# A change to a kernel

A Trainium2 kernel in raw Bass. Each change is traced through the code before it is run; then its result is given, and at the end why.

## The inputs

From the reference program:

~~~python
D_MODEL = 1024
BATCH = 1
SEQ = 512
DEPTH = 1
DEC_BATCH = 8
DEC_SEQ = 1
PAST_LEN = 2048
PAGE_SIZE = 128
HEAD_DIM = 64
N_HEADS = D_MODEL // HEAD_DIM
N_KV = 4
HPG = N_HEADS // N_KV
CMP_STRIDE = 16
CMP_BLOCK = 2 * CMP_STRIDE
CMP_HIDDEN = HEAD_DIM
SEL_BLOCK = 64
N_SELECT = 16
WINDOW = 512
Q_BLOCK = 128
S5_WIDTH = D_MODEL // 2
S5_CH = 16
S5_GROUPS = S5_WIDTH // S5_CH
S5_STATE = 64
D_FF = 4 * D_MODEL
D_Q = N_HEADS * HEAD_DIM
D_KV = N_KV * HEAD_DIM
D_IN = D_Q + 6 * D_KV + 3 * N_HEADS + S5_WIDTH + 2 * D_MODEL
SPLITS = [D_Q, D_Q + 6 * D_KV, D_Q + 6 * D_KV + 3 * N_HEADS, D_Q + 6 * D_KV + 3 * N_HEADS + S5_WIDTH]
EPS = 1e-6
NEG = -1e30
FORCE = 1e4
WIN_CACHE = min(WINDOW, PAST_LEN)
N_PAGES = PAST_LEN // PAGE_SIZE
N_PHYS = DEC_BATCH * N_PAGES + max(1, (DEC_BATCH * N_PAGES) // 4)
kernel_name = 'nsa_s5_gated_hybrid_step'
~~~

The reference program's inputs, by name, type and shape:

~~~text
x_prompt: float32 [1, 512, 1024]
x_sample: float32 [8, 1, 1024]
cache_kv_cmp: float32 [160, 128, 2, 4, 64]
cache_kv_slc: float32 [160, 128, 2, 4, 64]
state_kv_win: float32 [8, 512, 2, 4, 64]
state_s5: float32 [8, 32, 64, 2]
page_table: int32 [8, 16]
norm_mix_pre: float32 [1024]
norm_mix_post: float32 [1024]
norm_mlp_pre: float32 [1024]
norm_mlp_post: float32 [1024]
w_in: float32 [1024, 5168]
cmp_pe_k: float32 [32, 64]
cmp_w1_k: float32 [32, 64, 64]
cmp_w2_k: float32 [64, 64]
cmp_pe_v: float32 [32, 64]
cmp_w1_v: float32 [32, 64, 64]
cmp_w2_v: float32 [64, 64]
s5_a_re: float32 [32, 64]
s5_a_im: float32 [32, 64]
s5_log_dt: float32 [32]
s5_b_re: float32 [32, 64, 16]
s5_b_im: float32 [32, 64, 16]
s5_c_re: float32 [32, 16, 64]
s5_c_im: float32 [32, 16, 64]
s5_d: float32 [512]
s5_w_glu: float32 [512, 512]
s5_b_glu: float32 [512]
w_branch_nsa: float32 [1024, 1024]
w_branch_s5: float32 [512, 1024]
w_out: float32 [1024, 1024]
w_mlp_up: float32 [1024, 4096]
w_mlp_down: float32 [4096, 1024]
~~~

## The kernel

This version passes the check below. Parts that the changes do not touch are left out, as marked.

~~~python
from contextlib import ExitStack
import numpy as np
import concourse.bass as bass
from concourse import mybir
ALU = mybir.AluOpType
ACT = mybir.ActivationFunctionType
AX = mybir.AxisListType.X
F32 = mybir.dt.float32
BF16 = mybir.dt.bfloat16
I32 = mybir.dt.int32
P = 128
D = 1024
KD = D // P
T = 512
TT = T // P
NB = 8
NT = T + NB
# ... lines 18 to 22 left out
NH = NG * HPG
KVW = 2 * NG * DH
STRIDE = 16
NCH = N_PAGES * PAGE // STRIDE
NC = NCH - 1
NCP = T // STRIDE - 1
# ... lines 29 to 32 left out
G5, N5, C5 = 32, 64, 16
NST = G5 // 2
TAU = 4
NK = T // TAU
NCOL = NK + NB
UCW = NK + 2 * NB
# ... lines 39 to 45 left out
C_GN = C_KV + 3 * KVW
C_U = C_GN + 3 * NH
# ... lines 48 to 119 left out
def projection_units():
    u_tiles = [("gemm", ("win", (C_U, 512)), m, P, ("u", m)) for m in range(4)]
    rest = []
    prev = None
    for c in range(3):
        for m in range(4):
            rest.append(("gemm", ("win", (C_KV + KVW * c, 512)), m, P, ("kv", c, m)))
            if prev is not None:
                rest.append(("tr", *prev))
            prev = (c, m)
    rest.append(("tr", *prev))
# ... lines 131 to 152 stand in the diff
        def sb(name, shape, dt=F32):
            return ctx.enter_context(nc.sbuf_tensor(name, shape, dt))
        def sem(name):
            return ctx.enter_context(nc.semaphore(name))
# ... lines 157 to 161 left out
        QO = sb("QO", [P, 2 * KD * NT])
        KVU = sb("KVU", [P, 12 * NT])
        kvs = sb("kvs", [NB, 3 * KVW])
        R = sb("R", [P, 17920])
# ... lines 166 to 171 left out
        uT = KVU[:, 8 * NT:12 * NT].rearrange("p (k t) -> p k t", t=NT)
# ... lines 173 to 200 left out
        pmx = tiny(4)
        PS = ctx.enter_context(nc.psum_tensor("PS", [P, 8, 512], F32))
# ... lines 203 to 209 stand in the diff
        par_in = sem("par_in")
        nat_ready = sem("nat_ready")
# ... lines 212 to 223 left out
        zero_ready = sem("zero_ready")
# ... lines 225 to 230 left out
        pair_full = sem("pair_full")
        pair_free = sem("pair_free")
# ... lines 233 to 236 left out
        bb_ready = sem("bb_ready")
# ... lines 238 to 240 left out
        chunks_ready = sem("chunks_ready")
# ... lines 242 to 244 left out
        gp_ready = sem("gp_ready")
        tables_done = sem("tables_done")
        out_ready = sem("out_ready")
        lag_ready = sem("lag_ready")
# ... lines 249 to 254 left out
        w1_in = sem("w1_in")
# ... lines 256 to 326 left out
        ET = R[:, 0:4096].rearrange("p (r i c) -> p r i c", r=2, i=NST)
        GP = R[:, 4096:8192].rearrange("p (r i c) -> p r i c", r=2, i=NST)
        TO5 = R[:, 8192:10240].rearrange("p (i c) -> p i c", i=NST)
        FP = R[:, 10240:14336].rearrange("p (r i c) -> p r i c", r=2, i=NST)
        TAB = R[:, 10240:14336].rearrange("p (r i t) -> p r i t", r=2, i=NST)
        C0P = R[:, 14336:15360].rearrange("p (r i c) -> p r i c", r=2, i=NST)
# ... lines 333 to 337 left out
        UC = QO[:, KD * NT:KD * NT + NST * UCW].rearrange("p (i k) -> p i k", i=NST)
        KPS = QO[:, 6464:6976].rearrange("p (i c) -> p i c", i=NST)
        DI = QO[:, 6976:7488].rearrange("p (i c) -> p i c", i=NST)
# ... lines 341 to 343 left out
        nat = QO[0:NST, 3120:3504].rearrange("p (k c) -> p k c", k=3)
        ldt2 = QO[0:NST, 3504:3506]
# ... lines 346 to 351 left out
        W5 = [QO[:, c:c + T] for c in (1040, 1552, 3104, 3616)]
        EXT = (PS[:, 6, :], W5[0])
        BAS = KVU[:, 4 * NT:4 * NT + 2048].rearrange("p (r i t) -> p r i t", r=2, i=NST)
        st0 = KVU[:, 0:256]
        zst = QO[:, 2064:2064 + 2 * NT].rearrange("p (s t) -> p s t", s=2)
        kst = QO[:, 0:1024].rearrange("p (s t c) -> p s t c", s=2, t=TT)
# ... lines 358 to 368 stand in the diff
        QP = R[:, 9824:10336].rearrange("p (q b c) -> p q b c", q=2, b=NB)
# ... lines 370 to 477 left out
        CW = [(0, NB, 0, kind) for kind in range(2)]
# ... lines 479 to 511 left out
        def _(sp):
            sp.dma_start(consts[:, 0:P], a["consts"][:, 0:P]).then_inc(consts_in, 16)
            for t in range(TT):
                sp.dma_start(xtm[:, t, :], a["x_prompt"][0, P * t:P * t + P, :]).then_inc(x_in[t], 16)
            sp.dma_start(xtm[0:NB, TT, :], a["x_sample"].rearrange("b o d -> (b o) d")).then_inc(x_in[TT], 16)
# ... lines 517 to 523 stand in the diff
                sp.dma_start(bglu[:, :], a["s5_b_glu"].rearrange("(k p) -> p k", p=P),
                             allow_slow_non_contiguous=True).then_inc(vec_in, 16)
                sp.dma_start(pages[:, :], a["page_table"].rearrange("b (o n) -> o (b n)", o=1).to_broadcast(
                    [P, NB * N_PAGES])).then_inc(pages_in, 16)
            def state_load():
                sp.wait_ge(xn_ready, TT + 1)
                sp.dma_start(st0, a["state_s5"].rearrange("b (i g) n r -> (b i) (g n r)", g=2)).then_inc(h0_in, 16)
            wq = a["w_in"].rearrange("(k p) c -> p k c", p=P)
            slc = a["cache_kv_slc"].rearrange("n t k g d -> n t (k g d)")
            def compression_weights():
                sp.wait_ge(ends_full, 4)
                for k, kv in enumerate("kv"):
                    w1 = a[f"cmp_w1_{kv}"].rearrange("(f q s) (e i) h -> f q i (s e) h", f=2, q=4, e=2)
                    pe_ = a[f"cmp_pe_{kv}"].rearrange("(f q s) (e i) -> q i f (s e)", f=2, q=4, e=2)
                    for q in range(4):
                        for f in range(2):
                            col = 64 * (f ^ k)
# ... lines 541 to 547 stand in the diff
                if count == 0:
                    continue
                if n >= NS:
                    sp.wait_ge(slab_used, n - NS + 1)
                S = slab(n)
                done = slab_in[n % NS]
                if kind == "win":
# ... lines 555 to 561 left out
                elif kind == "q":
                    dst = S.rearrange("p (k h j d) -> p k h j d", k=KD, h=HPG, j=2)
                    for j in range(2):
                        for h in range(HPG):
                            c0 = ((2 * arg[0] + j) * HPG + h) * DH
                            sp.dma_start(dst[:, :, h, j, :], wq[:, :, c0:c0 + DH]).then_inc(done, 16)
                elif kind == "cmp":
                    for s_ in kv_store:
                        sp.wait_ge(s_, 16)
# ... lines 571 to 573 left out
                elif kind == "winrows":
                    kv, bh = arg
                    dst = S.rearrange("p (b g c) -> p b g c", b=4, g=4)
                    for b4 in range(4):
                        src = a["state_kv_win"][4 * bh + b4 if kv else 2 * b4 + bh].rearrange("(g t) k x d -> t k g (x d)", t=P)[:, kv]
                        sp.dma_start(dst[:, b4], src).then_inc(done, 16)
                elif kind in ("kpage", "vpage"):
                    sp.wait_ge(pages_in, 16)
                    kv = int(kind == "vpage")
                    dst = S.rearrange("p (x c) -> p x c", x=16)
                    for x in range(0, 16, 1 + (kind == "kpage")):
                        at = slab_page(arg, x, kind == "kpage")
                        v = sp.value_load(pages[0:1, at:at + 1], min_val=0, max_val=N_PHYS - 1)
                        sp.dma_start(dst[:, x, :], slc[bass.DynSlice(v, 1)].rearrange("o t c -> (o t) c")
                                     [:, 256 * kv:256 * kv + 256]).then_inc(done, 16)
# ... lines 589 to 591 left out
                elif kind == "gate":
                    dst = S.rearrange("p (w k c) -> p w k c", w=2, c=2 * P)
                    for w in range(2):
                        c0 = C_GM + w * D + 2 * P * arg[0]
                        sp.dma_start(dst[:, w], wq[:, :, c0:c0 + 2 * P]).then_inc(done, 16)
# ... lines 597 to 620 left out
        N_PAR = 3
        NORM_UNITS = [(t, half) for t in range(5) for half in range(2)]
        @block.gpsimd
        def _(pool):
            n_ch = [0]
            def link(ins):
                n_ch[0] += 1
# ... lines 628 to 643 stand in the diff
                nc.gpsimd.tensor_tensor(tp0, xi, xi, ALU.mult)
                link(nc.gpsimd.tensor_tensor(tp1, xr, xi, ALU.mult))
# ... lines 646 to 657 left out
            for to in upw:
                square(to, of)
                pool.sem_inc(power_ready, 1)
# ... lines 661 to 667 stand in the diff
                nc.gpsimd.tensor_tensor(gwk[:, 1], CT5[:, 1], AI, ALU.mult)
                nc.gpsimd.tensor_tensor(gwk[:, 2], CT5[:, 0], AI, ALU.mult)
                link(nc.gpsimd.tensor_tensor(gwk[:, 3], CT5[:, 1], AR, ALU.mult))
                for r, op in ((0, ALU.add), (1, ALU.subtract)):
                    for g in range(2):
                        rows, col = slice(64 * g, 64 * g + 64), 32 * k + 16 * g
# ... lines 674 to 676 left out
            pool.sem_inc(gp_ready, 1)
# ... lines 678 to 680 left out
            for n, (kind, arg, _, count) in enumerate(PLAN):
# ... lines 682 to 684 left out
                if kind == "cmp":
                    b, half = arg
                    for c in range(2):
                        pool.indirect_dma_start(
                            slab(n)[:, 2048 * c:2048 * c + 2048], None, cmp_rows, bass.IndirectOffsetOnAxis(
                                ap=row_cmp[:, 4 * b + 2 * half + c:4 * b + 2 * half + c + 1], axis=0)).then_inc(rows_in[n % NS], 16)
# ... lines 691 to 733 left out
        def _(act):
            n_ch = [0]
            def link(ins):
                n_ch[0] += 1
                ins.then_inc(act_ch, 1)
                act.wait_ge(act_ch, n_ch[0])
            def root(c0, c1, rows):
                return nc.scalar.activation(ssq[0:rows, c0:c1], ssq[0:rows, c0:c1], ACT.Sqrt, scale=1.0 / D,
                                            bias=epsb[0:rows, :])
            def rms(src, junk_, ready):
                for t, r in enumerate(ROWS):
                    ready(t)
                    link(nc.scalar.activation(junk_[0:r, :], src[0:r, t, :], ACT.Square,
                                              accum_out=ssq[0:r, t:t + 1]))
                    root(t, t + 1, r).then_inc(root_ready, 1)
# ... lines 749 to 754 stand in the diff
            rms(xtm, junk, lambda t: act.wait_ge(x_in[t], 16))
# ... lines 756 to 759 left out
            for r, name in enumerate(("s5_c_re", "s5_c_im")):
# ... lines 761 to 777 stand in the diff
                    for row in range(TAU - lag):
                        ins = nc.scalar.activation(
                            TO5[32 * row:32 * row + 32, :, 32 * (row + lag):32 * (row + lag) + 32],
                            KPS[32 * (TAU - 1 - lag):32 * (TAU - lag)], ACT.Copy)
                ins.then_inc(toe_ready, 1)
            nkv = 0
            for u, unit in enumerate(UNITS):
                act.wait_ge(pair_full, u + 1)
                kind = unit[0]
                pr = pair(u)
                if kind == "gemm" and unit[4][0] != "gn":
                    to = unit[4]
                    scale = 1.0
                    if to[0] == "u":
                        dst = uT[:, to[1], :]
                    elif to[0] == "q":
# ... lines 794 to 797 left out
                                act.wait_ge(s_, 16 * len(KV_TILES) // 4)
# ... lines 799 to 804 stand in the diff
                    ins = nc.scalar.activation(halves(dst), pr[:, :, 0:HALF], ACT.Copy, scale=scale)
                elif kind == "gemm":
                    nc.scalar.activation(gsT[:, 0:HALF], pr[0:3 * NH, 0, 0:HALF], ACT.Sigmoid)
                    nc.scalar.activation(gsT[:, HALF:T], pr[0:3 * NH, 1, 0:T - HALF], ACT.Sigmoid)
                    ins = nc.scalar.activation(gsTs[0:3 * NH, :], pr[0:3 * NH, 1, T - HALF:HALF], ACT.Sigmoid)
                elif kind == "tr":
                    c, m = unit[1:]
# ... lines 812 to 818 left out
                    nc.scalar.activation(dst, pr[:, 0, :].rearrange("p (t c) -> p t c", t=TT),
                                         ACT.Copy).then_inc(pair_free, 1)
                    act.wait_ge(pair_free, u + 1)
# ... lines 822 to 826 left out
                elif kind == "trg":
                    nc.scalar.activation(gs8[0:NB, :], pr[0:NB, 1, 0:3 * NH], ACT.Copy)
                    ins = nc.scalar.activation(gtm[:, :, :],
# ... lines 830 to 837 stand in the diff
                        act.wait_ge(zero_ready, 2)
                    src = pr[:, 0, :].rearrange("p (i g c) -> p g i c", g=2, c=C5)
                    for g in range(2):
                        rows = slice(64 * g, 64 * g + 64)
                        nc.scalar.activation(C0P[rows, r, :, 16 * g:16 * g + 16], src[rows, g], ACT.Copy,
                                             scale=-1.0 if r else 1.0)
                        ins = nc.scalar.activation(CT5[rows, r], src[rows, g], ACT.Copy, scale=-1.0 if r else 1.0)
                elif kind == "kk":
                    ins = nc.scalar.activation(KPS, pr[:, 0, :].rearrange("p (i c) -> p i c", i=NST), ACT.Copy)
                elif kind == "y":
                    ii = unit[1]
                    rows = slice(32 * ii, 32 * ii + 32)
                    src = pr[:, :, 0:2 * NCOL].rearrange("p h (m k) -> p h m k", m=2)
                    for tau in range(TAU):
                        nc.scalar.activation(uT[rows, :, tau:T:TAU].rearrange("p (h m) k -> p h m k", h=2),
                                             src[32 * tau:32 * tau + 32, :, :, NB:NCOL], ACT.Gelu_apprx_tanh)
                    ins = nc.scalar.activation(uT[rows, :, T:NT].rearrange("p (h m) b -> p h m b", h=2),
                                               src[0:32, :, :, 0:NB], ACT.Gelu_apprx_tanh)
                elif kind == "h0":
                    ins = nc.scalar.activation(h0T, pr[:, 0, 0:256].rearrange("p (r b i) -> p r b i", r=2, i=NST),
                                               ACT.Copy)
# ... lines 859 to 868 stand in the diff
                nc.scalar.activation(STS[:, :, r], PS[:, 4, P * r:P * r + P], ACT.Copy)
                ins = nc.scalar.activation(STP[:, :, r], PS[0:NST, 5, P * r:P * r + P], ACT.Copy)
# ... lines 871 to 881 left out
            def xt_evac(r, w):
# ... lines 883 to 886 left out
                nc.scalar.activation(XT[:, r % 8, 0:w], PS[:, bank, 0:w], ACT.Copy).then_inc(xt_ready, 1)
            def gelu(k, b):
# ... lines 889 to 892 left out
                nc.scalar.activation(GEL[:, 0:w], PRE[:, 0:w], ACT.Gelu_apprx_tanh).then_inc(gelu_ready, 1)
# ... lines 894 to 928 left out
            for n in range(NTK + 3):
# ... lines 930 to 939 left out
                if 2 <= n <= NTK + 1:
# ... lines 941 to 945 left out
                    nc.scalar.activation(blocks(m, PTP[:, m % 2, 0, :], P * (t + 1)),
                                         blocks(m, PS[:, 5, :], P * (t + 1)), ACT.Copy).then_inc(at_a, 1)
                if n >= 3 and TASKS[n - 3][3] == 1:
                    act.wait_ge(ao_full, n - 2)
                    nx = TASKS[n - 3][4]
                    nc.scalar.activation(out_block(n - 3), PS[:, 7, 0:P * nx].rearrange("p (x c) -> p x c", x=nx),
                                         ACT.Copy).then_inc(ao_free, 1)
            act.wait_ge(ao_free, NTK // 2)
            for m in range(4):
                u = U_GLU + m
                act.wait_ge(pair_full, u + 1)
                nc.scalar.activation(halves(sgl[:, m, :]), pair(u)[:, :, 0:HALF], ACT.Sigmoid,
                                     bias=bglu[:, m:m + 1]).then_inc(pair_free, 1)
# ... lines 959 to 975 left out
            for w in range(len(SU)):
# ... lines 977 to 980 left out
                for i, to in ((1, q1), (2, p5)):
                    act.wait_ge(pr_full, 7 * w + i)
                    nc.scalar.activation(to, product_of(w, i), ACT.Copy).then_inc(pr_copied, 1)
# ... lines 984 to 1011 left out
        def _(dve):
            n_ch = [0]
            def link(ins):
                n_ch[0] += 1
                ins.then_inc(dve_ch, 1)
                dve.wait_ge(dve_ch, n_ch[0])
            V = nc.vector
# ... lines 1019 to 1024 stand in the diff
                        dve.wait_ge(xnt_full, v + 1)
                        V.tensor_tensor(hT[:, 4 * half:4 * half + 4, P * t:P * t + w],
                                        PS[:, 4 + v % 4, 0:4 * w].rearrange("p (k c) -> p k c", k=4),
                                        gains[:, 4 * half:4 * half + 4].unsqueeze(2).to_broadcast([P, 4, w]),
# ... lines 1029 to 1031 left out
                for t, r in enumerate(ROWS):
# ... lines 1033 to 1036 left out
                    if t >= 2:
                        dve.wait_ge(xnt_full, first + 2 * (t - 1))
                    V.tensor_scalar(dst[0:r, t % 2, :], src[0:r, t, :], rstd[0:r, t:t + 1], None,
                                    ALU.mult).then_inc(xn_ready, 1)
# ... lines 1041 to 1049 stand in the diff
            V.tensor_tensor(mag, are, dt, ALU.mult)
            link(V.tensor_tensor(ang, aim, dt, ALU.mult))
            link(V.tensor_scalar(s5t, ang, 1.0 / TWO_PI, None, ALU.mult))
            link(V.tensor_scalar(s5t, s5t, RND, RND, ALU.add, ALU.subtract))
# ... lines 1054 to 1060 stand in the diff
            link(V.tensor_scalar(cs, s5t, -2.0, 1.0, ALU.mult, ALU.add))
            link(V.tensor_tensor(abr, mag, cs, ALU.mult))
# ... lines 1063 to 1087 left out
            dve.wait_ge(zero_ready, 1)
            for tau in range(TAU):
# ... lines 1090 to 1094 left out
                for r, op in ((0, ALU.subtract), (1, ALU.add)):
                    for g in range(2):
                        rows, col = slice(64 * g, 64 * g + 64), 32 * tau + 16 * g
                        ins = V.tensor_tensor(FP[rows, r, :, col:col + C5], bwk[rows, 2 * r], bwk[rows, 2 * r + 1], op)
                link(ins)
            dve.sem_inc(bb_ready, 1)
# ... lines 1101 to 1117 left out
            V.tensor_copy(BAS[:, 0, :, 1:2], upw[1][0].unsqueeze(2))
            link(V.tensor_copy(BAS[:, 1, :, 1:2], upw[1][1].unsqueeze(2)))
            for lev, m in enumerate((2, 4, 8, 16, 32)):
                dve.wait_ge(power_ready, lev + 3)
                u_r, u_i = (x.unsqueeze(2).to_broadcast([P, NST, m]) for x in upw[lev + 2])
# ... lines 1123 to 1128 stand in the diff
            for half in range(2):
                i8 = slice(8 * half, 8 * half + 8)
                u_r, u_i = (x[:, i8].unsqueeze(2).to_broadcast([P, 8, 64]) for x in upw[7])
                extend(TAB[:, 0, i8, 64:128], TAB[:, 1, i8, 64:128], TAB[:, 0, i8, 0:64], TAB[:, 1, i8, 0:64],
# ... lines 1133 to 1140 stand in the diff
                V.tensor_tensor(w4[0], h0T[:, 0], AR, ALU.mult)
                V.tensor_tensor(w4[1], h0T[:, 1], NI, ALU.mult)
# ... lines 1143 to 1152 left out
            link(V.tensor_tensor(pgf.rearrange("p (x n) -> p x n", n=4), pgf.rearrange("p (x n) -> p x n", n=4),
                                 consts[:, CO_PG:CO_PG + 4].unsqueeze(1).to_broadcast([P, 4 * NB, 4]), ALU.mult))
            link(V.tensor_reduce(pgr, pgf.rearrange("p (x n) -> p x n", n=4), AX, ALU.add))
# ... lines 1156 to 1162 stand in the diff
            f2, f3 = W5[2], W5[3]
            for ii in range(4):
                H = H5[ii % 2]
                ct, st = (TAB[:, r, ii::4, :].rearrange("p (h m) t -> p h m t", h=2) for r in range(2))
# ... lines 1167 to 1172 stand in the diff
                for r in range(2):
                    V.tensor_copy(H[:, r, :, 0:NB], h0T[:, r, :, ii::4].rearrange("p b m -> p m b"))
                dve.wait_ge(ends_full, ii + 1)
                br, bi = (PS[:, 4 + 2 * r:6 + 2 * r, 0:2 * NCOL].rearrange("p h (m k) -> p h m k", m=2)
                          for r in range(2))
                for r, b_ in enumerate((br, bi)):
                    V.tensor_copy(buS[:, r, :, ii::4].rearrange("p b (h m) -> p h m b", h=2), b_[:, :, :, NK:NCOL])
# ... lines 1180 to 1186 left out
                dve.wait_ge(ends_free, ii + 1)
# ... lines 1188 to 1197 left out
                V.tensor_copy(hSp[:, :, ii::4], H[:, :, :, HW - 1]).then_inc(h_ready, 1)
            sample_states()
            def permute(w):
                if w >= len(CW):
                    return
                k, b, half, kind = CW[w]
# ... lines 1204 to 1212 left out
            dve.wait_ge(pair_full, U_Y[3] + 1)
# ... lines 1214 to 1217 left out
            for k, b in enumerate(CB):
                permute(4 * k + 2)
                permute(4 * k + 3)
                kb = 2 * (k % 2)
# ... lines 1222 to 1231 left out
                for rows, acc in ((slice(0, 64), k4), (slice(64, 128), v4)):
                    ins = V.scalar_tensor_tensor(pr4[rows], acc[rows][:, :, 0:n - 1], pos[rows, 0:1],
                                                 sh4[rows][:, :, 1:n], ALU.add, ALU.add)
                ins.then_inc(pre_ready, 1)
                permute(4 * k + 4)
                dve.wait_ge(l2_full, k + 1)
# ... lines 1238 to 1250 stand in the diff
                if k == NB:
                    link(V.memset(QP[:, :, :, :], 0.0))
# ... lines 1253 to 1297 left out
            V.reduce_max(dmx[:, 0:1], SC[:, 0:NC], AX, negate=True).then_inc(sc_max, 1)
            dve.wait_ge(sc_exp, 1)
            link(V.reciprocal(dinv[:, 0:1], dsm[:, 0:1]))
            V.tensor_scalar(SC[:, 0:NC], SC[:, 0:NC], dinv[:, 0:1], None, ALU.mult).then_inc(pc_ready, 1)
# ... lines 1302 to 1350 left out
            for n in range(NTK + 2):
                if n < NTK:
# ... lines 1353 to 1359 left out
                    V.tensor_tensor(D_, D_, causal.to_broadcast([P, 2 * nx, P]), ALU.add).then_inc(as_mask, 1)
# ... lines 1361 to 1381 left out
            for j in range(4):
                rows = slice(32 * j, 32 * j + NH)
# ... lines 1384 to 1424 left out
            dve.wait_ge(pair_free, U_GLU + 4)
            for m in range(4):
                V.tensor_tensor(uT[:, m, :], uT[:, m, :], sgl[:, m, :], ALU.mult).then_inc(os5_ready, 1)
# ... lines 1428 to 1438 left out
            token_sums(uT, TU, 2).then_inc(tu_ready, 1)
            def yt_gain(g, m):
# ... lines 1441 to 1445 left out
                V.tensor_tensor(prompt, bank_of("t", g, m).rearrange("p (t c) -> p t c", t=TT),
                                gain[:, c].unsqueeze(1).to_broadcast([P, TT, P]), ALU.mult).then_inc(yg_ready, 1)
# ... lines 1448 to 1456 left out
            for w, (kind, c, x) in enumerate(SU):
# ... lines 1458 to 1504 left out
                if w == W_OUT - 1:
                    dve.wait_ge(tm_ready, 1)
                    V.tensor_tensor(TH[:, 1], mT[:, 4:8, HALF:NT], TH[:, 0], ALU.subtract).then_inc(tm_ready, 1)
# ... lines 1508 to 1525 left out
        def _(pe):
            M = nc.tensor.matmul
            def tp(out, in_, rows=P):
                return nc.tensor.transpose(out, in_, ident[0:rows, 0:rows])
            def norm_transposes(first, src):
                for v0, (t, half) in enumerate(NORM_UNITS):
                    v = first + v0
                    r = ROWS[t]
                    pe.wait_ge(xn_ready, first // 2 + t + 1)
# ... lines 1535 to 1540 left out
            def open_pair(u):
                if u >= 2:
                    pe.wait_ge(pair_free, u - 1)
            def gemm(u, lhs, rhs, w=P):
# ... lines 1545 to 1555 left out
            pe.wait_ge(par_in, 16 * N_PAR)
            pe.wait_ge(nat_ready, 1)
# ... lines 1558 to 1566 left out
            def projection(u, unit):
                open_pair(u)
                kind = unit[0]
                pr = pair(u)
                if kind == "gemm":
                    _, key, m, w, to = unit
# ... lines 1573 to 1577 left out
                    ins.then_inc(pair_full, 1)
                    if last_of[n] == u:
                        pe.wait_ge(pair_full, u + 1)
                        pe.sem_inc(slab_used, 1)
                    return
                if kind == "tr":
                    c, m = unit[1:]
                    src = kT[:, 2 * (c - 1) + m, :] if c > 0 and m < 2 else zst[:, m % 2, :]
                    ins = back(u, src)
                elif kind == "trg":
                    for t in range(TT):
                        tp(pr[:, 0, 48 * t:48 * t + 48], gsT[:, P * t:P * t + P], 48)
                    ins = tp(pr[0:NB, 1, 0:48], gsTs[0:48, :], 48)
# ... lines 1591 to 1604 stand in the diff
                                    start=(r == 0), stop=(r == 1))
                elif kind == "y":
                    ii = unit[1]
                    pe.wait_ge(h_ready, ii + 1)
                    if ii == 0:
                        pe.wait_ge(gp_ready, 1)
                        pe.wait_ge(toe_ready, 1)
                    H = H5[ii % 2]
                    for m in range(4):
                        i = 4 * m + ii
                        out = pr[:, m // 2, NCOL * (m % 2):NCOL * (m % 2) + NCOL]
                        M(out, TO5[:, i, :], UC[:, i, 0:NCOL], start=True, stop=False)
                        M(out, GP[:, 0, i, :], H[:, 0, m, 0:NCOL], start=False, stop=False)
                        ins = M(out, GP[:, 1, i, :], H[:, 1, m, 0:NCOL], start=False, stop=True)
                elif kind == "h0":
                    pe.wait_ge(h0_in, 16)
# ... lines 1621 to 1627 stand in the diff
                            ins = M(pr[64 * k:64 * k + 64, 0, 0:1], w1c[:, k, x, 64 * (f ^ k):64 * (f ^ k) + 64],
                                    peT[:, k, f, x:x + 1], start=(s == 0), stop=(s == 15))
# ... lines 1630 to 1640 stand in the diff
                        ins = M(PS[:, 4 + 2 * r + m // 2, NCOL * (m % 2):NCOL * (m % 2) + NCOL], ET[:, r, i, :],
                                UC[:, i, NB:UCW], start=True, stop=True)
# ... lines 1643 to 1650 stand in the diff
            for r in range(2):
                tp(PS[:, 4, P * r:P * r + P], hSs[:, r].rearrange("p b i -> p (b i)"))
                ins = tp(PS[0:NST, 5, P * r:P * r + P], hSp[:, r, :])
            ins.then_inc(st_full, 1)
            def layer1(w):
                k, b, half, kind = CW[w]
# ... lines 1657 to 1659 left out
                if kind == 1:
                    pe.sem_inc(slab_used, 1)
                bank = PS[:, 2 * (k % 2) + kind, :]
                for x in range(8):
# ... lines 1664 to 1671 left out
                    ins = M(out, w1c[:, kind, x, :], rhs, start=(x == 0), stop=(x == 7))
                ins.then_inc(l1_used, 1)
                if kind == 1 and (half == 1 or b == NB):
                    pe.wait_ge(l1_used, w + 1)
                    pe.sem_inc(acc_full, 1)
# ... lines 1677 to 1685 stand in the diff
                layer1(w)
# ... lines 1687 to 1699 left out
            def key_t(r):
# ... lines 1701 to 1711 left out
                if p == 1 and jj == 3:
                    pe.wait_ge(xt_full, r + 1)
                    pe.sem_inc(slab_used, 1)
            def key_s(r0):
# ... lines 1716 to 1723 left out
                if r0 % 16 == 12:
                    pe.wait_ge(xt_used, r0 + 4)
                    pe.sem_inc(s_full, 1)
# ... lines 1727 to 1859 left out
            for m in range(4):
                open_pair(U_GLU + m)
                ins = gemm(U_GLU + m, [S[:, k, P * m:P * m + P] for k in range(4)], [uT[:, k, :] for k in range(4)])
                ins.then_inc(pair_full, 1)
            pe.wait_ge(pair_full, U_GLU + 4)
            pe.sem_inc(slab_used, 1)
# ... lines 1866 to 1869 left out
            pe.wait_ge(pair_free, U_GLU + 4)
# ... lines 1871 to 1889 left out
            def yt_backs(tiles):
                for g, m in tiles:
# ... lines 1892 to 1899 left out
                    tp(bank_of("s", g, m)[0:NB, 0:P], src[:, m, T:NT]).then_inc(yt_full, 1)
            for w, (kind, c, x) in enumerate(SU):
# ... lines 1902 to 1948 left out
                if kind in ("gb", "s5") or w >= W_OUT and x % 2 == 1:
                    pe.wait_ge(pr_full, 7 * w + 7)
                    pe.sem_inc(slab_used, 1)
# ... lines 1952 to 1979 left out
~~~

## The check

Each version is built for the chip and then run in the instruction-level simulator with its race detector on. The run must end, and the outputs must be finite and agree with the reference within bounds. A version can fail by a data race, a semaphore race, a deadlock, NaN or inf, wrong values, a read of memory that it has not written, or a refusal by the build. The simulator fills memory that was never written with NaN and refuses most reads of bytes that still belong to an earlier tile.

## Change 1, to the kernel above

~~~diff
--- before.py
+++ after.py
@@ -131,22 +131,22 @@
     rest.append(("gemm", ("win", (C_GN, 3 * NH)), 0, 3 * NH, ("gn",)))
     q_units = [("gemm", ("q", (i // 4,)), i % 4, P, ("q", i)) for i in (6, 7, 4, 5, 0, 1, 2, 3)]
     rest += q_units[:1] + [("trg",)] + q_units[1:]
-    head = u_tiles[:2] + [("ct", ri) for ri in range(2)] + u_tiles[2:3]
-    head += [("ft", ri, q) for ri in range(2) for q in range(4)] + u_tiles[3:]
+    head = u_tiles[:2] + [("ct", ri) for ri in range(2)] + u_tiles[2:3] + [("kk",)]
+    head += [("ft", 0, q) for q in range(2)] + u_tiles[3:] + [("ft", 1, q) for q in range(2)]
     rest.insert(1, ("h0",))
-    rest.insert(1, ("kk",))
-    for ii, behind in enumerate((("tr", 0, 3), ("tr", 1, 0), ("tr", 1, 2), ("tr", 1, 3))):
+    for ii, behind in enumerate((("tr", 0, 1), ("tr", 0, 2), ("tr", 0, 3), ("tr", 1, 0))):
         rest.insert(rest.index(behind) + 1, ("y", ii))
     rest.insert(len(rest) - 2, ("pos",))
     return head, rest
 HEAD_UNITS, REST_UNITS = projection_units()
 UNITS = HEAD_UNITS + REST_UNITS
 N_UNITS_A = len(UNITS)
-U_FT = UNITS.index(("ft", 0, 0))
+U_FT = UNITS.index(("ft", 1, 1))
+U_CT = UNITS.index(("ct", 1))
 U_KK = UNITS.index(("kk",))
 U_Y = [UNITS.index(("y", ii)) for ii in range(4)]
-S_BEHIND = [UNITS.index(x) for x in (("kk",), ("tr", 0, 1), ("tr", 0, 2), ("tr", 1, 0))]
-COPIES_BEHIND = {("gemm", 0): 0, ("gemm", 1): 1, ("ft", 7): 2, ("gemm", 3): 3}
+ENDS_BEHIND = [("h0",), ("tr", 0, 0), ("y", 0), ("y", 1)]
+COPIES_BEHIND = {("ft", 1, 1): (0, 1), ("h0",): (2, 3)}
 KV_TILES = [(c, m) for c in range(3) for m in range(4)]
 def build(nc, a):
     with ExitStack() as ctx:
@@ -203,7 +203,7 @@
         consts_in = sem("consts_in")
         masks_in = sem("masks_in")
         x_in = [sem(f"x_in_{t}") for t in range(TT + 1)]
-        g_in = sem("g_in")
+        g_in = [sem(f"g_in_{w}") for w in range(2)]
         pages_in = sem("pages_in")
         rows_ready = sem("rows_ready")
         perm_ready = sem("perm_ready")
@@ -358,11 +358,11 @@
         gsT = zst[0:3 * NH, 0, 0:T]
         XT = QO[:, KD * NT:KD * NT + 4096].rearrange("p (s c) -> p s c", s=8)
         w1c = R[:, 0:4096].rearrange("p (k c) -> p k c", k=2)[:, :, 0:1024].rearrange("p k (s h) -> p k s h", s=8)
-        w2 = R[:, 1024:1088]
+        w2 = R[:, 1024:1152]
         SH = R[:, 3680:4192]
         PRE = R[:, 4192:4704]
         GEL = R[:, 4704:5216]
-        peT = R[:, 1088:1120].rearrange("p (k f x) -> p k f x", k=2, f=2)
+        peT = R[:, 1152:1184].rearrange("p (k f x) -> p k f x", k=2, f=2)
         kcT = R[:, 5216:5216 + 8 * 2 * (NC + 2)].rearrange("p (b q n) -> p b q n", b=8, q=2)
         vc = R[:, 7520:9824].rearrange("p (b c) -> p b c", b=9)
         ROWST = R[:, 9824:9824 + 6144].rearrange("p (w c) -> p w c", w=3)
@@ -517,7 +517,7 @@
             sp.dma_start(consts[:, P:CO_N], a["consts"][:, P:CO_N]).then_inc(masks_in, 16)
             for w, name in enumerate(("norm_mix_pre", "norm_mlp_pre")):
                 sp.dma_start(gT[:, w, :], a[name].rearrange("(k p) -> p k", p=P),
-                             allow_slow_non_contiguous=True).then_inc(g_in, 16)
+                             allow_slow_non_contiguous=True).then_inc(g_in[w], 16)
             def small_loads():
                 sp.dma_start(dvec[96:128, :], a["s5_d"].rearrange("(i c) -> c i", c=32),
                              allow_slow_non_contiguous=True).then_inc(vec_in, 16)
@@ -541,7 +541,9 @@
                             sp.dma_start(w1c[32 * q:32 * q + 32, k, :, col:col + 64], w1[f, q]).then_inc(w1_in, 16)
                             sp.dma_start(peT[32 * q:32 * q + 32, k, f], pe_[q, :, f],
                                          allow_slow_non_contiguous=True).then_inc(w1_in, 16)
-                    sp.dma_start(w2[64 * k:64 * k + 64, :], a[f"cmp_w2_{kv}"]).then_inc(w1_in, 16)
+                    for half in range(2):
+                        sp.dma_start(w2[64 * k:64 * k + 64, 64 * half:64 * half + 64],
+                                     a[f"cmp_w2_{kv}"]).then_inc(w1_in, 16)
             for n, (kind, arg, count, _) in enumerate(PLAN):
                 if (kind, arg) == ("q", (0,)):
                     compression_weights()
@@ -628,16 +630,11 @@
                 ins.then_inc(pool_ch, 1)
                 pool.wait_ge(pool_ch, n_ch[0])
             nc.gpsimd.memset(R[:, 10240:14336], 0.0).then_inc(zero_ready, 1)
+            nc.gpsimd.memset(C0P, 0.0).then_inc(zero_ready, 1)
             for r, name in enumerate(("s5_b_re", "s5_b_im")):
                 for g in range(2):
                     pool.dma_start(bld[64 * g:64 * g + 64, r, :, :], a[name].rearrange("(i g) n c -> g n i c", g=2)[g],
                                    allow_slow_non_contiguous=True).then_inc(bld_in, 16)
-            nc.gpsimd.memset(C0P, 0.0).then_inc(zero_ready, 1)
-            nc.gpsimd.memset(GP, 0.0)
-            nc.gpsimd.memset(TO5, 0.0)
-            nc.gpsimd.memset(UC[:, :, 0:NB], 0.0)
-            link(nc.gpsimd.memset(UC[:, :, NB + NK:UCW], 0.0))
-            pool.sem_inc(zero_ready, 1)
             pool.wait_ge(unit_ready, 1)
             def square(to, of):
                 (vr, vi), (xr, xi) = to, of
@@ -661,7 +658,12 @@
                 of = to
             for k in range(1, TAU):
                 times_a(apw[k], apw[k - 1])
-            pool.wait_ge(pair_free, UNITS.index(("ct", 1)) + 1)
+            nc.gpsimd.memset(GP, 0.0)
+            nc.gpsimd.memset(TO5, 0.0)
+            nc.gpsimd.memset(UC[:, :, 0:NB], 0.0)
+            link(nc.gpsimd.memset(UC[:, :, NB + NK:UCW], 0.0))
+            pool.sem_inc(zero_ready, 1)
+            pool.wait_ge(pair_free, U_CT + 1)
             for k in range(TAU):
                 AR, AI = (x.unsqueeze(2).to_broadcast([P, NST, C5]) for x in apw[k])
                 nc.gpsimd.tensor_tensor(gwk[:, 0], CT5[:, 0], AR, ALU.mult)
@@ -749,6 +751,9 @@
             for k, name in enumerate(("s5_a_re", "s5_a_im")):
                 act.dma_start(nat[:, k, :], a[name].rearrange("(i g) n -> i (g n)", g=2)).then_inc(par_in, 16)
             act.dma_start(ldt2, a["s5_log_dt"].rearrange("(i g) -> i g", g=2)).then_inc(par_in, 16)
+            act.wait_ge(par_in, 16 * N_PAR)
+            nc.scalar.activation(nat[:, 2, :].rearrange("p (g n) -> p g n", g=2),
+                                 ldt2.unsqueeze(2).to_broadcast([NST, 2, N5]), ACT.Copy).then_inc(nat_ready, 1)
             act.wait_ge(par_ready, 1)
             nc.scalar.activation(dt, ldt, ACT.Exp).then_inc(ldt_ready, 1)
             act.wait_ge(eps_ready, 1)
@@ -761,17 +766,16 @@
                 for g in range(2):
                     act.dma_start(CN[:, r, :, 64 * g:64 * g + 64],
                                   a[name].rearrange("(f g) c n -> (g c) f n", f=4)).then_inc(c_in, 16)
-            def chunk_copies(m):
-                act.wait_ge(pair_free, UNITS.index(("gemm", ("win", (C_U, 512)), m, P, ("u", m))) + 1)
+            def chunk_copies(ii):
+                act.wait_ge(pair_free, UNITS.index(("gemm", ("win", (C_U, 512)), 3, P, ("u", 3))) + 1)
                 act.wait_ge(zero_ready, 3)
-                for ii in range(4):
-                    rows = slice(32 * ii, 32 * ii + 32)
-                    for tau in range(TAU):
-                        nc.scalar.activation(UC[32 * tau:32 * tau + 32, 4 * m + ii, NB:NB + NK],
-                                             uT[rows, m, tau:T:TAU], ACT.Copy)
-                    nc.scalar.activation(UC[0:32, 4 * m + ii, 0:NB], uT[rows, m, T:NT], ACT.Copy)
-                    ins = nc.scalar.activation(UC[96:128, 4 * m + ii, NB + NK:UCW], uT[rows, m, T:NT], ACT.Copy)
-                ins.then_inc(chunks_ready, 1)
+                rows = slice(32 * ii, 32 * ii + 32)
+                for tau in range(TAU):
+                    nc.scalar.activation(UC[32 * tau:32 * tau + 32, ii::4, NB:NB + NK],
+                                         uT[rows, :, tau:T:TAU], ACT.Copy)
+                nc.scalar.activation(UC[0:32, ii::4, 0:NB], uT[rows, :, T:NT], ACT.Copy)
+                nc.scalar.activation(UC[96:128, ii::4, NB + NK:UCW], uT[rows, :, T:NT],
+                                     ACT.Copy).then_inc(chunks_ready, 1)
             def toeplitz():
                 act.wait_ge(lag_ready, 1)
                 for lag in range(TAU):
@@ -799,6 +803,7 @@
                         if to[1] == 6:
                             act.wait_ge(hs_ready, 1)
                     elif to[1] > 0 and to[2] < 2:
+                        act.wait_ge(gp_ready, 1)
                         dst = kT[:, 2 * (to[1] - 1) + to[2], :]
                     else:
                         dst = zst[:, to[2] % 2, :]
@@ -830,8 +835,8 @@
                                                pr[:, 0, 0:TT * 3 * NH].rearrange("p (t c) -> p t c", t=TT), ACT.Copy)
                 elif kind == "ft":
                     _, ri, q = unit
-                    ins = nc.scalar.activation(ET[:, ri, 4 * q:4 * q + 4, :],
-                                               pr[:, 0, :].rearrange("p (i c) -> p i c", i=4), ACT.Copy)
+                    ins = nc.scalar.activation(ET[:, ri, 8 * q:8 * q + 8, :],
+                                               pr.rearrange("p h (i c) -> p (h i) c", i=4), ACT.Copy)
                 elif kind == "ct":
                     r = unit[1]
                     if r == 0:
@@ -859,10 +864,9 @@
                 elif kind == "pos":
                     ins = nc.scalar.activation(pos, pr[:, 0, 0:1], ACT.Copy)
                 ins.then_inc(pair_free, 1)
-                key = (kind, unit[2]) if kind == "gemm" and unit[4][0] == "u" else ("ft", u - U_FT) if kind == "ft" else None
-                if key in COPIES_BEHIND:
-                    chunk_copies(COPIES_BEHIND[key])
-                if unit == ("h0",):
+                for ii in COPIES_BEHIND.get(unit, ()):
+                    chunk_copies(ii)
+                if unit == ("ft", 0, 1):
                     toeplitz()
             act.wait_ge(st_full, 1)
             for r in range(2):
@@ -1019,6 +1023,8 @@
             V.memset(epsb, EPS).then_inc(eps_ready, 1)
             def pre_norm(first, src, dst, gains, roots, make=None):
                 def evac(t):
+                    if t == 0:
+                        dve.wait_ge(g_in[first // 10], 16)
                     for half in range(2):
                         v = first + 2 * t + half
                         w = ROWS[t]
@@ -1041,9 +1047,6 @@
                     if t:
                         evac(t - 1)
                 evac(4)
-            dve.wait_ge(par_in, 16 * N_PAR)
-            V.tensor_copy(nat[:, 2, :].rearrange("p (g n) -> p g n", g=2),
-                          ldt2.unsqueeze(2).to_broadcast([NST, 2, N5])).then_inc(nat_ready, 1)
             dve.wait_ge(par_full, 1)
             V.tensor_copy(par3, PS[:, 0, 0:3 * NST]).then_inc(par_ready, 1)
             dve.wait_ge(ldt_ready, 1)
@@ -1054,7 +1057,6 @@
             link(V.scalar_tensor_tensor(ang2, s5t, -6.28125, ang, ALU.mult, ALU.add))
             link(V.scalar_tensor_tensor(ang2, s5t, -(TWO_PI - 6.28125), ang2, ALU.mult, ALU.add))
             V.tensor_scalar(ang2, ang2, 3.1415925, -3.1415925, ALU.min, ALU.max).then_inc(ang_ready, 1)
-            dve.wait_ge(g_in, 32)
             pre_norm(0, xtm, xn, gT[:, 0, :], 0)
             dve.wait_ge(trig_ready, 1)
             link(V.tensor_tensor(s5t, sh, sh, ALU.mult))
@@ -1123,6 +1125,8 @@
                 extend(BAS[:, 0, :, m:2 * m], BAS[:, 1, :, m:2 * m], BAS[:, 0, :, 0:m], BAS[:, 1, :, 0:m], u_r, u_i,
                        (NST, m))
             dve.wait_ge(pair_free, U_KK + 1)
+            link(V.tensor_tensor(KPS[96:128], KPS[96:128], DI[96:128], ALU.add))
+            dve.sem_inc(lag_ready, 1)
             V.tensor_copy(TAB[:, 0, :, 0:64], BAS[:, 0])
             link(V.tensor_copy(TAB[:, 1, :, 0:64], BAS[:, 1]))
             dve.wait_ge(power_ready, 8)
@@ -1133,8 +1137,6 @@
                        u_r, u_i, (8, 64))
             dve.wait_ge(dve_ch, n_ch[0])
             dve.sem_inc(tables_done, 1)
-            link(V.tensor_tensor(KPS[96:128], KPS[96:128], DI[96:128], ALU.add))
-            dve.sem_inc(lag_ready, 1)
             def sample_states():
                 w4 = [w[:, 0:P].rearrange("p (b i) -> p b i", b=NB) for w in W5]
                 AR, AI, NI = (x.unsqueeze(1).to_broadcast([P, NB, NST]) for x in (abr, abi, nabi))
@@ -1156,7 +1158,6 @@
             V.tensor_scalar(row_cmp[:, :], pgr, 1.0, consts[:, CO_ROW + 1:CO_ROW + 2],
                             ALU.mult, ALU.add).then_inc(rows_ready, 1)
             dve.wait_ge(rows_ready, 1)
-            dve.wait_ge(gp_ready, 1)
             dve.wait_ge(pair_free, UNITS.index(("h0",)) + 1)
             quad = "p (h m t) -> p h m t"
             t1, t2, xr, xi = (w.rearrange(quad, h=2, m=2) for w in W5)
@@ -1167,6 +1168,8 @@
                 hr, hi = (H[:, r, :, NB + 1:HW].rearrange("p (h m) t -> p h m t", h=2) for r in range(2))
                 V.tensor_copy(DEC.rearrange("p (m t) -> p m t", m=4),
                               mag4[:, ii::4].unsqueeze(2).to_broadcast([P, 4, NK]))
+                if ii == 1:
+                    dve.wait_ge(gp_ready, 1)
                 if ii >= 2:
                     dve.wait_ge(pair_full, U_Y[ii - 2] + 1)
                 V.memset(H[:, :, :, NB:NB + 1], 0.0)
@@ -1238,13 +1241,13 @@
                 if b < NB:
                     for j in range(2):
                         V.tensor_copy(kcT[64 * j:64 * j + 64, b, :, 0:NC],
-                                      PS[0:64, kb, 0:4 * NC].rearrange("p (q j n) -> p q j n", q=2, j=2)
+                                      PS[64 * j:64 * j + 64, kb, 0:4 * NC].rearrange("p (q j n) -> p q j n", q=2, j=2)
                                       [:, :, j, :])
                 else:
                     link(V.memset(KCZ, 0.0))
                     for j in range(2):
                         V.tensor_copy(KCZ[64 * j:64 * j + 64, :, j, :],
-                                      PS[0:64, kb, 0:4 * NCP].rearrange("p (q j n) -> p q j n", q=2, j=2)
+                                      PS[64 * j:64 * j + 64, kb, 0:4 * NCP].rearrange("p (q j n) -> p q j n", q=2, j=2)
                                       [:, :, j, :])
                 V.tensor_copy(vc[0:n - 1, b, :], PS[0:n - 1, kb + 1, 0:256]).then_inc(l2_ready, 1)
                 permute(4 * k + 5)
@@ -1591,14 +1594,15 @@
                 elif kind == "ft":
                     _, ri, q = unit
                     pe.wait_ge(bb_ready, 1)
-                    for i in range(4):
-                        ins = tp(pr[:, 0, P * i:P * i + P], FP[:, ri, 4 * q + i, :])
+                    for i in range(8):
+                        ins = tp(pr[:, i // 4, P * (i % 4):P * (i % 4) + P], FP[:, ri, 8 * q + i, :])
                 elif kind == "ct":
                     pe.wait_ge(c_in, 16 * 4)
                     for f in range(4):
                         ins = tp(pr[:, 0, P * f:P * f + P], CN[:, unit[1], f, :])
                 elif kind == "kk":
-                    pe.wait_ge(pair_free, UNITS.index(("ct", 1)) + 1)
+                    pe.wait_ge(pair_free, U_CT + 1)
+                    pe.wait_ge(bb_ready, 1)
                     for i in range(NST):
                         for r in range(2):
                             ins = M(pr[:, 0, 32 * i:32 * i + 32], FP[:, r, i, :], C0P[:, r, i, :],
@@ -1621,7 +1625,7 @@
                     for r in range(2):
                         ins = tp(pr[:, 0, P * r:P * r + P], st0[:, r:256:2])
                 elif kind == "pos":
-                    pe.wait_ge(w1_in, 16 * 34)
+                    pe.wait_ge(w1_in, 16 * 36)
                     for s in range(16):
                         f, x = s // 8, s % 8
                         for k in range(2):
@@ -1630,11 +1634,11 @@
                 ins.then_inc(pair_full, 1)
             def chunk_ends(ii):
                 if ii == 0:
-                    pe.wait_ge(pair_free, U_FT + 8)
-                    pe.wait_ge(chunks_ready, 4)
+                    pe.wait_ge(pair_free, U_FT + 1)
                     pe.wait_ge(tables_done, 1)
                 else:
                     pe.wait_ge(ends_free, ii)
+                pe.wait_ge(chunks_ready, ii + 1)
                 for r in range(2):
                     for m in range(4):
                         i = 4 * m + ii
@@ -1643,8 +1647,8 @@
                 ins.then_inc(ends_full, 1)
             for u, unit in enumerate(UNITS):
                 projection(u, unit)
-                if u in S_BEHIND:
-                    chunk_ends(S_BEHIND.index(u))
+                if unit in ENDS_BEHIND:
+                    chunk_ends(ENDS_BEHIND.index(unit))
             pe.wait_ge(pair_free, UA)
             pe.wait_ge(hs_ready, 1)
             pe.wait_ge(h_ready, 4)
@@ -1677,9 +1681,9 @@
             def layer2(k):
                 n = NC if CB[k] < NB else NCP
                 pe.wait_ge(gelu_ready, k + 1)
-                M(PS[0:64, 2 * (k % 2), 0:4 * n], w2[0:64, :], GEL[0:64, 0:4 * n], start=True, stop=True)
+                M(PS[:, 2 * (k % 2), 0:4 * n], w2[0:64, :], GEL[0:64, 0:4 * n], start=True, stop=True)
                 for g in range(4):
-                    ins = M(PS[0:n, 2 * (k % 2) + 1, 64 * g:64 * g + 64], GEL[64:128, n * g:n * g + n], w2[64:128, :],
+                    ins = M(PS[0:n, 2 * (k % 2) + 1, 64 * g:64 * g + 64], GEL[64:128, n * g:n * g + n], w2[64:128, 0:64],
                             start=True, stop=True)
                 ins.then_inc(l2_full, 1)
             for w in range(len(CW)):
~~~

### Trace

1. Hunks in the diff's order.
- Units: `kk` and the four paired `ft` units move, `h0` stays at rest index 1, the `y` units come earlier. U_FT now names the last `ft`; U_CT, ENDS_BEHIND and COPIES_BEHIND change.
- `g_in` becomes two semaphores.
- `w2` is 128 columns wide and `peT` shifts to 1152.
- SP loads `w2` twice.
- Pool: the C0P memset moves up; the GP, TO5 and UC memsets and zero_ready 3 move behind `times_a`.
- ACT: takes the `nat` copy, `chunk_copies` goes per `ii`, `toeplitz` runs after `("ft", 0, 1)`, and kT evacuation waits gp_ready.
- ACT `ft` evacuation covers two banks.
- DVE: the g_in wait moves, the KPS add moves before the TAB copies, and gp_ready moves to ii 1.
- DVE reads layer-2 results at partitions 64*j.
- PE: `ft` has 8 transposes, `kk` waits bb_ready, w1_in becomes 36, `chunk_ends` waits change, and layer2 writes 128 partitions.

2. Unit numbers. Head: u0=0, u1=1, ct0=2, ct1=3, u2=4, kk=5, ft(0,0)=6, ft(0,1)=7, u3=8, ft(1,0)=9, ft(1,1)=10. Rest: kv00=11, h0=12, kv01=13, tr00=14, kv02=15, tr01=16, y0=17, kv03=18, tr02=19, y1=20, and so on. So U_KK is 5 and U_FT is 10. In the old order the head held 14 units and `kk` was 15, behind all eight `ft` units.

3. `g_in`: each load increments its own semaphore by 16 and `evac(0)` waits `g_in[first // 10]`. With first 0 the index is 0. A second norm with first 10 would use 1. That avoids counting a mixture of two DMAs.

4. `nat` copy on ACT: `act.wait_ge(par_in, 16 * N_PAR)` waits for all three DMAs (48). The copy carries nat_ready, for which PE waits. A step-0 source on ACT is an ordinary read pattern.

5. `w2` and `peT`: `w2` ends at 1152 and `peT` occupies 1152 to 1184. The k=1 half of `w1c` starts at 2048, and k=0 covers 0 to 1024, so nothing overlaps. The count per k is 4*(2*2)=16 DMAs of w1 and pe plus 2 for `w2`, hence 36 over both. That matches `16 * 36`.

6. layer2: `w2[0:64, :]` has K=64 and M=128, and N is at most 4*127=508 fp32, one bank. The two column halves hold the same weights, so partitions 64..127 duplicate 0..63; DVE then reads `PS[64 * j:...]`, aligned to its output. The value matrix uses `0:64`. Sound.

7. Does `kk` deadlock? It waits for pair_free 4 and bb_ready. The printed DVE producer needs zero_ready 1, and Pool does its squares and `times_a` before its pair_free wait. The ct evacuation needs zero_ready 2, reached early. No cycle appears in the printed lines; some DVE waits there are left out.

8. Which bytes does `kk` protect? `FP = R[:, 10240:14336]` and `TAB = R[:, 10240:14336]` are the same bytes. DVE does `dve.wait_ge(pair_free, U_KK + 1)`, then the KPS add, then `V.tensor_copy(TAB[:, 0, :, 0:64], BAS[:, 0])` and the r=1 copy. The value waited for was 16, which implied that every `ft` had read FP. It is now 6, met when ACT has evacuated unit 5.

9. After that PE still reads FP: `tp(pr[:, i // 4, ...], FP[:, ri, 8 * q + i, :])` for units 6, 7, 9 and 10. Unit 6 reads FP[:, 0, 0:8], whose columns 0:64 of each i are what the first TAB copy overwrites. Units 9 and 10 read FP[:, 1] after the u3 gemm.

10. Could another wait close it? Between the pair_free wait and the copies stand only `link` (dve_ch) and `dve.sem_inc(lag_ready, 1)`. The next wait, `power_ready, 8`, comes from Pool, which does not depend on `ft`. The preceding power_ready waits are likewise Pool's. `U_FT` is waited for only by PE in `chunk_ends`. The Trainium skill's overview states that engines run in parallel and synchronize only through semaphores, so nothing orders DVE's write against PE's later reads. The race is real, and the transposes may also read table values.

11. TO5: Pool's `nc.gpsimd.memset(TO5, 0.0)` now follows the power loop and `times_a`; zero_ready 3 marks its end. `toeplitz()` now runs on ACT after unit 7 and waits only `lag_ready`. ACT's first `zero_ready, 3` wait is in `chunk_copies`, after unit 10. DVE's path to lag_ready waits power_ready at most 7 (lev 4) and pair_free 6, neither of which follows the memset. A late memset could erase blocks, so this is a second unordered pair of writes.

12. UC: `chunk_copies(ii)` waits for u3's evacuation and zero_ready 3, fills `ii::4`, and PE waits chunks_ready ii+1. Its reads at `4*m+ii` match that subset. PE's `chunk_ends(0)` behind h0 follows (0,1) after unit 10, and (2,3) need no PE progress beyond h0. This holds.

13. gp_ready: the DVE wait at ii 1 and ACT's at the kT write guard CT5 and gwk; their addresses are left out, so no verdict rests on them. Pool needs `unit_ready` 1 and pair_free 4, neither of which comes behind these waits, so neither wait can hang.

14. Weighing. The layer-2, g_in, w2 and UC edits hold. Two orderings were lost: FP reads by `ft` against TAB writes, since `kk` no longer stands behind `ft`; and the TO5 memset against `toeplitz`. The first is present whatever the timing, as no semaphore path links the two sides; wrong values would only follow from it. The expected result is a data race report.

Verdict before the run: it fails with a data race (chance of passing: 4 in 100).

### Result

The version failed with a data race.

~~~text
RaceCondition: Single-core race (core 0)
WRITE(R) without proper synchronization with prior op READ(R) which is PE instruction #132, but this WRITE is only synchronized with PE instructions through #131.
Prior Instruction I-8637 :  PE Matmult wait:S[bb_ready]>=1 out=[dt.float32@PS_set:[[4096, 128], [1, 128]]] in=[dt.float32@consts_set:[[734, 128], [1, 128]], dt.float32@R_set+10240:[[17920, 128], [1, 128]]] start_tensor_calc=True stop_tensor_calc=True is_transpose=True tile_size=(128, 128) tile_position=(0, 0) 
Current Instruction I-5838 : DVE TensorCopy out=[dt.float32@R_set+10240:[[17920, 128], [128, 16], [1, 64]]] in=[dt.float32@KVU_set+2080:[[6240, 128], [1, 1024]]] 
~~~

## Trying a fix

Steps 8 to 10 found it: I-5838 is DVE's first TAB copy, I-8637 a PE transpose of FP, both at R+10240. DVE needs `pair_free` 11 there; waiting after `lag_ready` keeps `toeplitz()` early. Step 11's TO5 ordering needs `zero_ready` 3.

~~~diff
--- before.py
+++ after.py
@@ -779,4 +779,5 @@
             def toeplitz():
                 act.wait_ge(lag_ready, 1)
+                act.wait_ge(zero_ready, 3)
                 for lag in range(TAU):
                     for row in range(TAU - lag):
@@ -1128,4 +1129,5 @@
             link(V.tensor_tensor(KPS[96:128], KPS[96:128], DI[96:128], ALU.add))
             dve.sem_inc(lag_ready, 1)
+            dve.wait_ge(pair_free, U_FT + 1)
             V.tensor_copy(TAB[:, 0, :, 0:64], BAS[:, 0])
             link(V.tensor_copy(TAB[:, 1, :, 0:64], BAS[:, 1]))
~~~

Count 11 on `pair_free` comes after ACT evacuated unit 10, so every FP transpose has ended before TAB is written. No cycle shows: `toeplitz()` gets `lag_ready` before DVE's new wait, and Pool reaches `zero_ready` 3 before its own `pair_free` wait. The main risk is a second race among left-out addresses, such as scratch overlapping the moved memsets or the earlier `zst` writes. Chance of passing: 77 in 100.

The patched version passed the check.

The passing run confirms that no race is reported with both waits in place, though not on a chip, where the patched version was not run. The patch cures the fault. "DVE needs `pair_free` 11" overstates it: PE's reads end at `pair_full` 11, so that count would do, while `pair_free` 11 also waits for ACT's evacuation. Given up is any overlap of the TAB copies with units 6 to 10. No run tested the TO5 wait alone.

## Why change 1 failed

Before the change `kk` was unit 15, behind all eight `ft` units, so DVE's wait on `U_KK + 1` implied that PE had read every FP column. The rule is from the Trainium skill's overview: engines synchronize only through semaphores, and unsynced concurrent access to the same memory is a real hazard. A chip could therefore transpose table values into `ET`; not run.

The trace in hindsight. The forecast of a data race was right; steps 8 to 10 decided it.

Step 11's second fault is real in the printed lines, but no run reported it. The patched version does not have it: `toeplitz` now also waits for `zero_ready` 3. In the kernel before the change, `toeplitz` came after `h0`, behind `chunk_copies`, which waited for that count.

Step 7 left part of its cycle check to left-out DVE waits; the patched version ends with the same unit order, which settles that doubt. Step 13 left the bytes behind `gp_ready` open.

One detail of step 1 is false: `h0` did not stay at rest index 1. The old `rest.insert(1, ("kk",))` came after its own insert and left it at index 2, unit 16; it is now at index 1, unit 12. Nothing in the verdict rests on that.

To carry over. When units on one queue are reordered, list each wait on a unit's number and ask which other units it covered only by standing behind them, above all where two names alias the same SBUF columns, as `FP` and `TAB` do.
